# Rework of the attention output projection schedule and of the RMS-norm square sums: new PSUM banks, early partial accumulation, moved modulation chunks, vector-side accumulation of squares

A Trainium2 kernel in raw Bass, reviewed for correctness before it was run.

## The reference

~~~python
import jax, jax.numpy as jnp
from jax import lax
import numpy as np
D_MODEL = 1024
BATCH = 1
SEQ = 512
DEPTH = 2
N_HEADS = 16
HEAD_DIM = D_MODEL // N_HEADS
D_FF = -(-8 * D_MODEL // (3 * 256)) * 256
BLOCK_Q = 128
N_A = DEPTH // 2
N_B = DEPTH - N_A
EPS = 1e-6
kernel_name = "yoco_stickbreak_fox_adaln"
def rms_norm(x, g):
    xf = x.astype(jnp.float32)
    y = xf * lax.rsqrt(jnp.mean(xf * xf, axis=-1, keepdims=True) + EPS)
    return (y * g.astype(jnp.float32)).astype(x.dtype)
def modulate(h, shift, scale):
    return h * (1.0 + scale[:, None, :]) + shift[:, None, :]
def split_heads(t):
    b, s, _ = t.shape
    return t.reshape(b, s, N_HEADS, HEAD_DIM).transpose(0, 2, 1, 3)
def merge_heads(t):
    b, h, s, d = t.shape
    return t.transpose(0, 2, 1, 3).reshape(b, s, h * d)
def to_blocks(t):
    b, h, s = t.shape[:3]
    t = t.reshape((b, h, s // BLOCK_Q, BLOCK_Q) + t.shape[3:])
    return jnp.moveaxis(t, 2, 0)
def from_blocks(t):
    nb, b, h, bq, d = t.shape
    return jnp.moveaxis(t, 0, 2).reshape(b, h, nb * bq, d)
def stick_breaking_attention(q, k, v):
    s_len = q.shape[2]
    scale = HEAD_DIM ** -0.5
    kpos = jnp.arange(s_len)
    def block(args):
        qb, start = args
        z = jnp.einsum('bhqd,bhkd->bhqk', qb, k).astype(jnp.float32) * scale
        qpos = start + jnp.arange(BLOCK_Q)
        mask = kpos[None, :] < qpos[:, None]
        log_1m = jnp.where(mask, jax.nn.log_sigmoid(-z), 0.0)
        log_rest = lax.cumsum(log_1m, axis=3, reverse=True) - log_1m
        a = jnp.where(mask, jnp.exp(jax.nn.log_sigmoid(z) + log_rest), 0.0)
        return jnp.einsum('bhqk,bhkd->bhqd', a.astype(v.dtype), v)
    starts = jnp.arange(s_len // BLOCK_Q) * BLOCK_Q
    return from_blocks(lax.map(block, (to_blocks(q), starts)))
def forgetting_attention(q, k, v, fcum):
    s_len = q.shape[2]
    scale = HEAD_DIM ** -0.5
    kpos = jnp.arange(s_len)
    def block(args):
        qb, fq, start = args
        logit = jnp.einsum('bhqd,bhkd->bhqk', qb, k).astype(jnp.float32) * scale
        logit = logit + fq[..., :, None] - fcum[:, :, None, :]
        qpos = start + jnp.arange(BLOCK_Q)
        mask = kpos[None, :] <= qpos[:, None]
        p = jax.nn.softmax(jnp.where(mask, logit, -jnp.inf), axis=-1)
        return jnp.einsum('bhqk,bhkd->bhqd', p.astype(v.dtype), v)
    starts = jnp.arange(s_len // BLOCK_Q) * BLOCK_Q
    return from_blocks(lax.map(block, (to_blocks(q), to_blocks(fcum), starts)))
def swiglu(h, w_in, w_down):
    g, u = jnp.split(h @ w_in, 2, axis=-1)
    return (jax.nn.silu(g) * u) @ w_down
def setup_inputs(seed: int = 0) -> dict:
    key = jax.random.key(seed)
    ks = jax.random.split(key, 20)
    D, H, F, dh = D_MODEL, N_HEADS, D_FF, HEAD_DIM
    f32 = jnp.float32
    def w(k, shape, fan_in, mult=1.0):
        return jax.random.normal(k, shape, f32) * (mult * fan_in ** -0.5)
    def gain(k, shape):
        return 1.0 + 0.02 * jax.random.normal(k, shape, f32)
    return {
        "x": jax.random.normal(ks[0], (BATCH, SEQ, D), f32),
        "c": jax.random.normal(ks[1], (BATCH, D), f32),
        "ada_w": w(ks[2], (DEPTH, D, 6 * D), D, 0.5),
        "ada_b": 0.02 * jax.random.normal(ks[3], (DEPTH, 6 * D), f32),
        "norm_attn_g": gain(ks[4], (DEPTH, D)),
        "norm_ffn_g": gain(ks[5], (DEPTH, D)),
        "w_ffn_in": w(ks[6], (DEPTH, D, 2 * F), D),
        "w_ffn_down": w(ks[7], (DEPTH, F, D), F),
        "sb_w_qkv": w(ks[8], (N_A, D, 3 * D), D),
        "sb_w_o": w(ks[9], (N_A, D, D), D),
        "kv_ada_w": w(ks[10], (D, 2 * D), D, 0.5),
        "kv_ada_b": 0.02 * jax.random.normal(ks[11], (2 * D,), f32),
        "kv_norm_g": gain(ks[12], (D,)),
        "w_kvf": w(ks[13], (D, 2 * D + H), D),
        "b_f": jax.random.uniform(ks[14], (H,), f32, 1.0, 4.0),
        "k_norm_g": gain(ks[15], (dh,)),
        "fox_w_q": w(ks[16], (N_B, D, D), D),
        "q_norm_g": gain(ks[17], (N_B, dh)),
        "fox_w_o": w(ks[18], (N_B, D, D), D),
    }
def reference(x, c, ada_w, ada_b, norm_attn_g, norm_ffn_g, w_ffn_in, w_ffn_down,
              sb_w_qkv, sb_w_o, kv_ada_w, kv_ada_b, kv_norm_g, w_kvf, b_f,
              k_norm_g, fox_w_q, q_norm_g, fox_w_o):
    D = D_MODEL
    c_act = jax.nn.silu(c.astype(jnp.float32)).astype(x.dtype)
    k_sh = v_sh = fcum = None
    for layer in range(DEPTH):
        mod = c_act @ ada_w[layer] + ada_b[layer]
        sh_a, sc_a, g_a, sh_f, sc_f, g_f = jnp.split(mod, 6, axis=-1)
        if layer < N_A:
            h = modulate(rms_norm(x, norm_attn_g[layer]), sh_a, sc_a)
            q, k, v = jnp.split(h @ sb_w_qkv[layer], 3, axis=-1)
            o = stick_breaking_attention(split_heads(q), split_heads(k), split_heads(v))
            mix = merge_heads(o) @ sb_w_o[layer]
        else:
            if layer == N_A:
                kv_shift, kv_scale = jnp.split(c_act @ kv_ada_w + kv_ada_b, 2, axis=-1)
                hk = modulate(rms_norm(x, kv_norm_g), kv_shift, kv_scale)
                proj = hk @ w_kvf
                k_sh = rms_norm(split_heads(proj[..., :D]), k_norm_g)
                v_sh = split_heads(proj[..., D:2 * D])
                log_f = jax.nn.log_sigmoid(proj[..., 2 * D:].astype(jnp.float32) + b_f)
                fcum = lax.cumsum(log_f, axis=1).transpose(0, 2, 1)
            i = layer - N_A
            h = modulate(rms_norm(x, norm_attn_g[layer]), sh_a, sc_a)
            q = rms_norm(split_heads(h @ fox_w_q[i]), q_norm_g[i])
            o = forgetting_attention(q, k_sh, v_sh, fcum)
            mix = merge_heads(o) @ fox_w_o[i]
        x = x + g_a[:, None, :] * mix
        h = modulate(rms_norm(x, norm_ffn_g[layer]), sh_f, sc_f)
        x = x + g_f[:, None, :] * swiglu(h, w_ffn_in[layer], w_ffn_down[layer])
    return x
_drawn_inputs = setup_inputs
def setup_inputs(seed=0):
    import zlib
    import numpy as np
    out = dict(_drawn_inputs(seed))
    spreads = {}
    factors = {'norm_attn_g': 8.0,
     'norm_ffn_g': 6.88,
     'kv_ada_b': 8.0,
     'kv_norm_g': 8.0,
     'k_norm_g': 8.0,
     'q_norm_g': 8.0}
    for name, (base, spread) in spreads.items():
        noise = np.random.default_rng([zlib.crc32(name.encode()), seed]).standard_normal(out[name].shape)
        drawn = base * np.exp(spread * noise) if base else spread * noise
        out[name] = __import__('jax').numpy.asarray(drawn.astype(out[name].dtype))
    for name, factor in factors.items():
        out[name] = (out[name] * factor).astype(out[name].dtype)
    return out
~~~

## The kernel before

This version passed the check below.

Parts that the change does not touch are left out, as marked.

~~~python
from contextlib import ExitStack
import concourse.bass as bass
from concourse import mybir
F32 = mybir.dt.float32
F32R = mybir.dt.float32r
ACT = mybir.ActivationFunctionType
ALU = mybir.AluOpType
AX = mybir.AxisListType
P = 128
SLOTS = 3
EPS = 1e-6
NEG = -(2.0 ** 100)
EXP_LN_SET = 6
N_CONSTS = 20
def after(eng, sem, n):
    if not isinstance(n, int) or n > 0:
        eng.wait_ge(sem, n)
def build(nc, x, c, ada_w, ada_b, norm_attn_g, norm_ffn_g, w_ffn_in, w_ffn_down, sb_w_qkv, sb_w_o,
          kv_ada_w, kv_ada_b, kv_norm_g, w_kvf, b_f, k_norm_g, fox_w_q, q_norm_g, fox_w_o, out):
    _, S, D = x.shape
    FF = w_ffn_down.shape[1]
    H = b_f.shape[0]
    DH = D // H
    KT = D // P
    FT = FF // P
    TB = S // P
    NP = H // 2
    SPAN = [S - P * i for i in range(TB)]
    OFF = [sum(SPAN[:i]) for i in range(TB)]
    PK = sum(SPAN)
    AT = [slice(o, o + n) for o, n in zip(OFF, SPAN)]
    HB = 4
    U_O, U_F, U_D, U_L = 3 * NP, 3 * NP + KT, 3 * NP + KT + 2 * FT, 3 * NP + KT + 2 * FT + 3 * KT
    CH = 512
    M_SHA, M_SCA, M_GA, M_SHF, M_SCF, M_GF = [KT * i for i in range(6)]
    M_KVSH, M_KVSC, M_L1 = 6 * KT, 7 * KT, 8 * KT
    NM = 14 * KT
    G_ATT, G_FFN, G_KV, G_C, G_K, G_Q, G_BF = 0, 2 * KT, 4 * KT, 5 * KT, 6 * KT, 6 * KT + 1, 6 * KT + 2
    NG = 6 * KT + 3
    ADA_F = 4 + NP + 2
    ADA_D = ADA_F + FT // 3
    ADA_N = NM // (CH // P)
    assert ADA_D + KT - 1 == ADA_N
    HBASE = [0, KT, 2 * KT, 4 * KT]
    with ExitStack() as ctx:
        def sem(name):
            return ctx.enter_context(nc.semaphore(name))
        def sb(scope, name, shape, dt=F32):
            return scope.enter_context(nc.sbuf_tensor(name, shape, dt))
        bank = [ctx.enter_context(nc.psum_tensor(f"bank{i}", [P, 512], F32)) for i in range(8)]
        PA, PB = bank[0], bank[1]
        OB = bank[2:4]
        Z = bank[4:8]
        xT = sb(ctx, "xT", [P, KT, S])
        h_hi = sb(ctx, "h_hi", [P, KT, S], F32R)
        h_lo = sb(ctx, "h_lo", [P, KT, S], F32R)
        raw = sb(ctx, "raw", [P, SLOTS, 8, P])
        w_hi = sb(ctx, "w_hi", [P, SLOTS, 8, P], F32R)
        w_lo = sb(ctx, "w_lo", [P, SLOTS, 8, P], F32R)
        sq = sb(ctx, "sq", [P, 2, S])
        tmp = sb(ctx, "tmp", [P, 2, S])
        rstd = sb(ctx, "rstd", [P, S])
        ident = sb(ctx, "ident", [P, P])
# ... lines 64 to 79 left out
        fcum_dram = nc.dram_tensor("fcum_scratch", [2, H, S], F32, kind="Internal").ap()
# ... lines 81 to 132 left out
        ada_in = [sem(f"ada_in{i}") for i in range(4)]
        x_in, rows_in, wf_in, fcum_out = (sem(n) for n in ("x_in", "rows_in", "wf_in", "fcum_out"))
        out_done = [sem("out_done0"), sem("out_done1")]
        frow_in = [sem("frow_in0"), sem("frow_in1")]
        split_hi, split_lo, unit_used = sem("split_hi"), sem("split_lo"), sem("unit_used")
        consts, rows_zero, wf_zero = sem("consts"), sem("rows_zero"), sem("wf_zero")
        rows_T, cols_w, silu_c = sem("rows_T"), sem("cols_w"), sem("silu_c")
        x_T, x_ready = sem("x_T"), sem("x_ready")
        acc_step, mod_sum, mod_w, amod_w = sem("acc_step"), sem("mod_sum"), sem("mod_w"), sem("amod_w")
        sq_w, sq_sum, rs_ln, rs_w = sem("sq_w"), sem("sq_sum"), sem("rs_ln"), sem("rs_w")
        ht_w, hhi_w, hlo_w = sem("ht_w"), sem("hhi_w"), sem("hlo_w")
        wfs_hi, wfs_lo = sem("wfs_hi"), sem("wfs_lo")
        f_sum, f_y, f_act, f_dve, f_split = sem("f_sum"), sem("f_y"), sem("f_act"), sem("f_dve"), sem("f_split")
        qhi_w, khi_w, vhi_w = sem("qhi_w"), sem("khi_w"), sem("vhi_w")
        qlo_w, klo_w, vlo_w = sem("qlo_w"), sem("klo_w"), sem("vlo_w")
        vT_w, v_T = sem("vT_w"), sem("v_T")
        qk_sq, qk_sum, qk_ln, qk_rs, qk_n = sem("qk_sq"), sem("qk_sum"), sem("qk_ln"), sem("qk_rs"), sem("qk_n")
        z_sum, z_abs, z_exp, z_ln = sem("z_sum"), sem("z_abs"), sem("z_exp"), sem("z_ln")
        soft_w, softhi_w, softlo_w = sem("soft_w"), sem("softhi_w"), sem("softlo_w")
# ... lines 152 to 158 left out
        WQKV = [(ka(sb_w_qkv[0]), ka(sb_w_qkv[0]), ka(sb_w_qkv[0])), (ka(fox_w_q[0]), ka(w_kvf), ka(w_kvf))]
        CQKV = [(0, D, 2 * D), (0, 0, D)]
        WO = [ka(sb_w_o[0]), ka(fox_w_o[0])]
        DSL = bass.ds
        block = ctx.enter_context(nc.Block())
        @block.sync
        def _(sp):
            def load(u, src, nk=8):
                b, e = u
                after(sp, split_lo, b - 2 + 3 * e)
                sp.dma_start(raw[:, b % SLOTS, 0:nk, :], src).then_inc(raw_in[b % SLOTS], 16)
            sp.wait_ge(rows_zero, 1)
            rows = [(rows1, 0, ada_b[0]), (rows1, 6 * KT, kv_ada_b), (rows1, 8 * KT, ada_b[1]),
# ... lines 172 to 211 left out
        def _(pool):
# ... lines 213 to 263 left out
            def load_frow(s, p, static):
                for hb in range(2):
                    src = fcum_dram[:, 2 * p + hb, :] if static else \
                        fcum_dram[:, DSL(2 * p + hb, 1), :].rearrange("a b s -> a (b s)")
                    pool.dma_start(frow[32 * hb:32 * hb + 2, s, :].bitcast(F32), src).then_inc(frow_in[s], 16)
            load_frow(0, 0, True)
            load_frow(1, 1, True)
# ... lines 271 to 275 left out
        def _(pe):
            def mm(dst, w, m, start, stop):
                return nc.tensor.matmul(dst, w, m, start=start, stop=stop, skip_group_check=True)
            def passes(dst, wh, wl, xh, xl, start, stop):
                mm(dst, wh, xh, start, False)
                mm(dst, wh, xl, False, False)
                return mm(dst, wl, xh, False, stop)
            def unit(dst, u, xh, xl, nk=8, k0=0, start=True, stop=True, ready=None):
                b, e = u
                s = b % SLOTS
                after(pe, split_lo, b + 1 + 3 * e)
                for k in range(nk):
                    if ready:
                        ready(k0 + k)
                    last = passes(dst, w_hi[:, s, k, :], w_lo[:, s, k, :], xh[:, k0 + k, :], xl[:, k0 + k, :],
                                  start and k == 0, stop and k == nk - 1)
                last.then_inc(unit_used, 1)
            def together(units, ready):
                for _, u in units:
                    pe.wait_ge(split_lo, u + 1)
                for k in range(KT):
                    ready(k)
                    for dst, u in units:
                        last = passes(dst, w_hi[:, u % SLOTS, k, :], w_lo[:, u % SLOTS, k, :], h_hi[:, k, :],
                                      h_lo[:, k, :], k == 0, k == KT - 1)
                        if k == KT - 1:
                            last.then_inc(unit_used, 1)
            def modulation(ch, b):
                after(pe, acc_step, 8 * ch + 8)
                after(pe, mod_w, ch)
                for j in range(4):
                    last = mm(b[:, j:j + 1], acc[:, j * P:(j + 1) * P], ones[:, 0:1], j == 0, True)
                last.then_inc(mod_sum, 1)
            def square_sum(n, t, s, first=False, last=False):
                after(pe, sq_w, KT * n + t + 1)
                if first and n == 1:
                    pe.wait_ge(mod_w, NP + 4)
                mm(PA[:, :], ones[:, :], sq[:, s, :], first, last).then_inc(sq_sum, 1)
            def scores(l, p, s, h, hb, first=False):
                b = att[l]
                r = slice(DH * hb, DH * hb + DH)
                G = 8 * p + 4 * hb
                if hb == 0:
                    after(pe, qlo_w, NP * l + p + 1)
                    after(pe, klo_w, NP * l + p + 1)
                    if l == 1:
                        pe.wait_ge(frow_in[s], 32 * (h + 1))
                        if first:
                            pe.wait_ge(vlo_w, NP + 1)
                for i in range(HB):
                    if l == 0:
                        after(pe, phi_w, G + i - 3)
                        n = SPAN[i]
                        passes(Z[i][:, 0:n], b["k_hi"][r, s, i * P:(i + 1) * P], b["k_lo"][r, s, i * P:(i + 1) * P],
                               b["q_hi"][r, s, i * P:S], b["q_lo"][r, s, i * P:S], True, False)
                        mm(Z[i][:, 0:P], ident_r[:, :], maskS_r[:, :], False, True).then_inc(z_sum, 1)
                    else:
                        after(pe, plo_w, 8 * NP + G + i - 3)
# ... lines 334 to 336 left out
                        mm(Z[i][:, 0:n], ones_r[32 * hb:32 * hb + 2, :], frow[32 * hb:32 * hb + 2, s, 0:n], False, False)
                        mm(Z[i][:, n - P:n], ident_r[:, :], maskF_r[:, :], False, True).then_inc(z_sum, 1)
            def middle(l, p, hb):
                G = 8 * p + 4 * hb
# ... lines 341 to 358 left out
            def weigh(l, p, s, hb):
                b = att[l]
                G = 8 * p + 4 * hb
# ... lines 362 to 377 left out
            def sum_q(l, p):
                if l == 1:
                    after(pe, qk_sq, 2 * p + 1)
                    after(pe, vlo_w, NP * l + p)
                    mm(PB[:, :], headones[:, :], sq[:, 0, :], True, True).then_inc(qk_sum, 1)
            def project_k(l, p):
                if l == 0:
# ... lines 385 to 389 left out
            def sum_k(l, p):
                if l == 1:
                    after(pe, qk_sq, 2 * p + 2)
                    after(pe, qk_n, 2 * p + 1)
                    mm(PA[:, :], headones[:, :], sq[:, 0, :], True, True).then_inc(qk_sum, 1)
            def project_v(l, p):
                if l == 0:
                    after(pe, qlo_w, p + 1)
                    unit(PA[:, :], (U_L * l + 2, p), h_hi, h_lo)
                else:
                    after(pe, qk_ln, 2 * p + 2)
                    unit(PA[:, :], (U_L * l + 2, p), hk_hi, hk_lo)
            def transpose_v(l, p, b=PB):
                after(pe, vT_w, NP * l + p + 1)
                if b is PB:
                    after(pe, qk_n if l else klo_w, 2 * p + 2 if l else p + 1)
                for i in range(TB):
                    last = nc.tensor.transpose(b[:, i * P:(i + 1) * P], sq[:, 1, i * P:(i + 1) * P], ident[:, :])
                last.then_inc(v_T, 1)
            def step(l, p, s, h, first=False, last=False):
                scores(l, p, s, h, 0, first)
                if not first:
                    weigh(l, p - 1, 1 - s, 1)
                if not last:
                    project_q(l, p + 1)
                middle(l, p, 0)
                if not last:
                    sum_q(l, p + 1)
                    project_k(l, p + 1)
                scores(l, p, s, h, 1)
                if not last:
                    sum_k(l, p + 1)
                weigh(l, p, s, 0)
                if not last:
                    project_v(l, p + 1)
                middle(l, p, 1)
                if not last:
                    transpose_v(l, p + 1)
                if l == 0:
                    modulation(p + 4, PA)
            pe.wait_ge(consts, N_CONSTS)
            pe.wait_ge(rows_in, 16 * 14)
            nc.tensor.transpose(Z[0][:, 0:NM], rows1[0:NM, :], ident[0:NM, 0:NM]).then_inc(rows_T, 1)
            nc.tensor.transpose(Z[1][:, 0:NG], rows2[0:NG, :], ident[0:NG, 0:NG]).then_inc(rows_T, 1)
            pe.wait_ge(x_in, 16)
            for t in range(KT):
                after(pe, x_ready, t - 1)
                for b in range(TB):
                    last = nc.tensor.transpose(OB[t % 2][:, b * P:(b + 1) * P], x_nat[:, b, t * P:(t + 1) * P],
                                               ident[:, :])
                last.then_inc(x_T, 1)
            for t in range(KT):
                square_sum(0, t, t % 2, t == 0, t == KT - 1)
            for ch in range(4):
                modulation(ch, PB)
            for l in range(2):
                base = U_L * l
                hb0, hb1 = HBASE[2 * l], HBASE[2 * l + 1]
                if l == 0:
                    pe.wait_ge(mod_w, 4)
                    together([(PA[:, :], 0), (PB[:, :], 1)], lambda k: pe.wait_ge(hlo_w, k + 1))
                    project_v(0, 0)
                    transpose_v(0, 0)
                else:
                    pe.wait_ge(wfs_lo, 1)
                    pe.wait_ge(split_lo, base + 1)
                    pe.wait_ge(mod_w, ADA_N)
                    dst = ((OB[0], wf_hi, wf_lo), (PB, w_hi[:, base % SLOTS], w_lo[:, base % SLOTS]))
                    for k in range(KT):
                        pe.wait_ge(hlo_w, hb0 + k + 1)
                        for b, (bk, wh, wl) in enumerate(dst):
                            last = passes(bk[:, :], wh[:, k, :], wl[:, k, :], hk_hi[:, k, :], hk_lo[:, k, :],
                                          k == 0, k == KT - 1)
                            if k == KT - 1:
                                last.then_inc(unit_used if b else f_sum, 1)
                    unit(Z[2][:, :], (base + 1, 0), hk_hi, hk_lo)
                    pe.wait_ge(qk_sq, 1)
                    mm(Z[0][:, :], headones[:, :], sq[:, 0, :], True, True).then_inc(qk_sum, 1)
                    transpose_v(1, 0, Z[3])
                    unit(PA[:, :], (base + 2, 0), h_hi, h_lo, ready=lambda k: pe.wait_ge(hlo_w, hb0 + KT + k + 1))
                    pe.wait_ge(qk_sq, 2)
                    mm(Z[1][:, :], headones[:, :], sq[:, 0, :], True, True).then_inc(qk_sum, 1)
                step(l, 0, 0, 0, first=True)
                with pe.Fori(0, NP // 2 - 1) as i:
                    step(l, 2 * i + 1, 1, i)
                    step(l, 2 * i + 2, 0, i + 1)
                step(l, NP - 1, 1, NP // 2 - 1, last=True)
                weigh(l, NP - 1, 1, 1)
                o_hi, o_lo = att[l]["o_hi"], att[l]["o_lo"]
                for t in range(KT):
                    if t >= 3:
                        pe.wait_ge(x_ready, KT * (2 * l + 1) + t - 2)
                    unit(Z[t % 3][:, :], (base + U_O + t, 0), o_hi, o_lo,
                         ready=(lambda k: pe.wait_ge(olo_w, 2 * NP * l + 2 * (k + 1))) if t == 0 else None)
                    if t > 0:
                        square_sum(2 * l + 1, t - 1, (t - 1) % 2, t == 1)
                    if l == 0 and t in (3, 6):
                        modulation(12 + t // 6, PB)
                square_sum(2 * l + 1, KT - 1, (KT - 1) % 2, last=True)
                def feed(u, e, r, free, ch=None):
                    after(pe, m_w, free)
                    unit(bank[2 + 2 * r][:, :], (u, e), h_hi, h_lo)
                    if ch is not None:
                        modulation(ch, PB)
                    unit(bank[3 + 2 * r][:, :], (u + 1, e), h_hi, h_lo)
                def feed3(i):
                    for r in range(3):
                        feed(base + U_F + 2 + 2 * r, 2 * i, r, FT * l + 3 * i + max(r - 1, 0),
                             ch=i + ADA_F if l == 0 and r == 2 else None)
                together([(bank[6][:, :], base + U_F), (bank[7][:, :], base + U_F + 1)],
                         lambda k: pe.wait_ge(hlo_w, hb1 + k + 1))
                feed3(0)
                with pe.Fori(1, FT // 3) as i:
                    feed3(i)
                m_hi, m_lo = mid[l]
                def down(t, s, first=False):
                    if not first:
                        pe.wait_ge(x_ready, KT * (2 * l + 2) + t - 1)
                    for j, (k0, k1) in enumerate(((0, 8), (8, 16), (16, FT))):
                        if l == 0 and j == 1 and not (first and s == 0):
                            modulation(t + ADA_D - 1, PB)
                        unit(bank[2 + s][:, :], (base + U_D + j, t), m_hi, m_lo, k1 - k0, k0, j == 0, j == 2,
                             ready=(lambda k: pe.wait_ge(mlo_w, FT * l + k + 1)) if first else None)
                down(0, 0, True)
                down(1, 1, True)
                if l == 0:
                    square_sum(2, 0, 0, first=True)
                with pe.Fori(1, KT // 2) as i:
                    down(2 * i, 0)
                    if l == 0:
                        square_sum(2, 2 * i - 1, 1)
                    down(2 * i + 1, 1)
                    if l == 0:
                        square_sum(2, 2 * i, 0)
                if l == 0:
                    square_sum(2, KT - 1, 1, last=True)
            pe.wait_ge(x_ready, KT * 5)
            for k in range(2 * TB):
                after(pe, y_w, k - 3)
                for j in range(4):
                    t = 4 * (k % 2) + j
                    last = nc.tensor.transpose(Z[k % 4][:, j * P:(j + 1) * P], xT[:, t, (k // 2) * P:(k // 2 + 1) * P],
                                               ident[:, :])
                last.then_inc(y_T, 1)
        @block.scalar
        def _(act):
            A = nc.scalar.activation
            def exp_ln_tables():
                act.add_instruction(mybir.InstLoadActFuncSet(name=nc.get_next_instruction_name(),
                                                             act_func_set_id=EXP_LN_SET, ins=[], outs=[]))
            def split(u):
                b, e = u
                s = b % SLOTS
                after(act, unit_used, b - 2 + 3 * e)
                after(act, raw_in[s], 16 * (b // SLOTS + 1 + e))
                nc.scalar.copy(w_hi[:, s, :, :], raw[:, s, :, :]).then_inc(split_hi, 1)
            def square(n, t, s):
                after(act, x_ready, KT * n + t + 1)
                after(act, sq_sum, KT * n + t - 1)
                A(sq[:, s, :], xT[:, t, :], ACT.Square).then_inc(sq_w, 1)
            def norm(n, between=None):
                act.wait_ge(sq_sum, KT * (n + 1))
                A(rstd[:, :], PA[:, :], ACT.Ln, bias=epsc[:, 0:1], scale=1.0 / D).then_inc(rs_ln, 1)
                act.wait_ge(rs_ln, n + 1)
                A(rstd[:, :], rstd[:, :], ACT.Exp, scale=-0.5).then_inc(rs_w, 1)
                sets = {0: [(M_SHA, h_hi)], 1: [(M_SHF, h_hi)], 2: [(M_KVSH, hk_hi), (M_L1 + M_SHA, h_hi)],
                        3: [(M_L1 + M_SHF, h_hi)]}[n]
                for m, (sh, hi) in enumerate(sets):
                    for t in range(KT):
                        act.wait_ge(ht_w, HBASE[n] + KT * m + t + 1)
                        A(hi[:, t, :], tmp[:, t % 2, :], ACT.Identity,
# ... lines 561 to 563 left out
            def chain(l, p, hb):
                G = 8 * p + 4 * hb
# ... lines 566 to 583 left out
            def soft_highs(l, p, hb):
                G = 8 * p + 4 * hb
# ... lines 586 to 589 left out
            def weights(l, p, hb):
                G = 8 * p + 4 * hb
# ... lines 592 to 676 left out
            for l in range(2):
# ... lines 678 to 692 left out
                else:
# ... lines 694 to 724 left out
                    act.wait_ge(v_T, NP + 1)
                    nc.scalar.copy(att[1]["v_hi"][:, 0, :], Z[3][:, :]).then_inc(vhi_w, 1)
                    act.wait_ge(qk_sum, 2)
                    A(rstd[:, :], Z[1][:, :], ACT.Ln, bias=epsc[:, 0:1], scale=1.0 / DH).then_inc(qk_ln, 1)
# ... lines 729 to 731 left out
                    act.wait_ge(qk_n, 2)
                    nc.scalar.copy(att[1]["q_hi"][:, 0, :], tmp[:, 0, :]).then_inc(qhi_w, 1)
                    split((base + 1, 1))
                    split((base + 2, 1))
# ... lines 736 to 745 left out
                def feed(u, e, n, r):
# ... lines 747 to 754 left out
                    dst = dst[:, f, :] if isinstance(f, int) else dst[:, DSL(f, 1), :].rearrange("q a s -> q (a s)")
                    nc.scalar.copy(dst, b).then_inc(mhi_w, 1)
                    split((u + 4, e))
                def feed3(i):
                    for r in range(3):
                        feed(base + U_F + 2 + 2 * r, 2 * i, FT * l + 3 * i + 1 + r, r)
                feed(base + U_F, 0, FT * l, 2)
                feed3(0)
                with act.Fori(1, FT // 3) as i:
                    feed3(i)
                def down(t, s, more=3):
                    for j in range(more):
                        split((base + U_D + 3 + j, t))
                    if l == 0:
                        after(act, x_ready, KT * 2 + t + 1)
                        after(act, sq_sum, KT * 2 + t - 1)
                        src = xT[:, t, :] if isinstance(t, int) else xT[:, DSL(t, 1), :].rearrange("q a s -> q (a s)")
                        A(sq[:, s, :], src, ACT.Square).then_inc(sq_w, 1)
                with act.Fori(0, KT // 2 - 1) as i:
                    down(2 * i, 0)
                    down(2 * i + 1, 1)
                down(KT - 2, 0)
                down(KT - 1, 1, more=3 if l == 0 else 0)
        @block.vector
        def _(dve):
            V = nc.vector
            def split(u):
                b, e = u
                s = b % SLOTS
                after(dve, split_hi, b + 1 + 3 * e)
                V.tensor_tensor(w_lo[:, s, :, :], raw[:, s, :, :], w_hi[:, s, :, :].bitcast(F32),
                                ALU.subtract).then_inc(split_lo, 1)
            def lo(dst, v, hi):
                return V.tensor_tensor(dst, v, hi.bitcast(F32), ALU.subtract)
            def ada_chunk(ch, parts=range(4)):
                for o in range(2 * parts[0], 2 * parts[-1] + 2):
                    r, k = o // 2, o % 2
# ... lines 792 to 794 left out
                    if o == 0:
                        after(dve, mod_sum, ch)
                        V.tensor_scalar(acc[:, :], ada[:, r, k, :], cc, None, ALU.mult).then_inc(acc_step, 1)
                    else:
                        after(dve, acc_step, 8 * ch + o)
                        V.scalar_tensor_tensor(acc[:, :], ada[:, r, k, :], cc, acc[:, :], ALU.mult,
                                               ALU.add).then_inc(acc_step, 1)
            def mods_out(ch, b):
                after(dve, mod_sum, ch + 1)
                o = slice(4 * ch, 4 * ch + 4) if isinstance(ch, int) else DSL(4 * ch, 4)
                V.tensor_tensor(mods[:, o], b[:, 0:4], mod_bias[:, o], ALU.add).then_inc(mod_w, 1)
            def gain(j, sc, g):
                V.scalar_tensor_tensor(amod[:, j, :], mods[:, sc:sc + KT], 1.0, gains[:, g:g + KT], ALU.add,
                                       ALU.mult).then_inc(amod_w, 1)
            def norm(n, between=None):
                sets = {0: [(0, M_SHA, h_hi, h_lo)], 1: [(1, M_SHF, h_hi, h_lo)],
                        2: [(3, M_KVSH, hk_hi, hk_lo), (2, M_L1 + M_SHA, h_hi, h_lo)],
                        3: [(4, M_L1 + M_SHF, h_hi, h_lo)]}[n]
                dve.wait_ge(rs_w, n + 1)
                def modulated(m, t):
                    if KT * m + t >= 2:
# ... lines 816 to 818 left out
                def low(m, t):
                    _, sh, hi, lo_ = sets[m]
                    dve.wait_ge(hhi_w, HBASE[n] + KT * m + t + 1)
                    V.scalar_tensor_tensor(lo_[:, t, :], tmp[:, t % 2, :], mods[:, sh + t:sh + t + 1],
                                           hi[:, t, :].bitcast(F32), ALU.add, ALU.subtract).then_inc(hlo_w, 1)
                order = [(m, t) for m in range(len(sets)) for t in range(KT)]
                modulated(*order[0])
                for a, b in zip(order, order[1:] + [None]):
                    if b:
                        modulated(*b)
                    low(*a)
                    if a[0] == 1:
                        between(a[1])
            def add_x(stage, t, src, unit_n, g):
                after(dve, unit_used, unit_n)
                if isinstance(t, int):
                    d, gc = xT[:, t, :], mods[:, g + t:g + t + 1]
                else:
                    d, gc = xT[:, DSL(t, 1), :].rearrange("q a s -> q (a s)"), mods[:, DSL(t + g, 1)]
                V.scalar_tensor_tensor(d, src, gc, d, ALU.mult, ALU.add).then_inc(x_ready, 1)
            def chain(l, p, hb):
                G = 8 * p + 4 * hb
                if l == 0:
                    for i in range(HB):
                        after(dve, z_ln, G + i + 1)
                        V.scalar_tensor_tensor(soft[:, AT[i]], Z[i][:, 0:SPAN[i]], 0.0, soft[:, AT[i]], ALU.max,
                                               ALU.add).then_inc(soft_w, 1)
                    for i in range(HB):
                        after(dve, softhi_w, G + i + 1)
                        lo(soft_lo[:, AT[i]], soft[:, AT[i]], soft_hi[:, AT[i]]).then_inc(softlo_w, 1)
                else:
# ... lines 850 to 852 left out
                    after(dve, max_w, G + HB)
                    V.tensor_scalar(stat[:, 1, :], stat[:, 0, :], -1.0, None, ALU.mult).then_inc(negmax_w, 1)
                    after(dve, p_exp, G + HB)
                    V.reciprocal(stat[:, 3, :], stat[:, 2, :]).then_inc(inv_w, 1)
                    after(dve, inv_w, 2 * p + hb + 1)
                    for i in range(HB):
                        o = P * (i * (i + 1) // 2)
                        V.tensor_scalar(prob[:, o:o + P * (i + 1)], prob[:, o:o + P * (i + 1)], stat[:, 3, i:i + 1],
                                        None, ALU.mult).then_inc(p_norm, 1)
            def weights(l, p, hb):
                G = 8 * p + 4 * hb
                b = att[l]
                for i in range(HB):
                    after(dve, phi_w, 8 * NP * l + G + i + 1)
                    src = Z[i][:, 0:SPAN[i]] if l else wgt[:, AT[i]]
                    lo(b["p_lo"][:, AT[i]], src, b["p_hi"][:, AT[i]]).then_inc(plo_w, 1)
            def out_lo(l, p, hb):
                r = slice(DH * hb, DH * hb + DH)
# ... lines 871 to 889 left out
            def k_last(l, p, s):
                b = att[l]
                if l == 0:
                    after(dve, khi_w, p + 1)
                    lo(b["k_lo"][:, s, :], PB[:, :], b["k_hi"][:, s, :]).then_inc(klo_w, 1)
                else:
                    after(dve, qk_rs, 2 * p + 2)
                    V.scalar_tensor_tensor(tmp[:, 1, :], PB[:, :], gains[:, G_K:G_K + 1], rstd[:, :], ALU.mult,
                                           ALU.mult).then_inc(qk_n, 1)
                    after(dve, khi_w, NP + p + 1)
                    lo(b["k_lo"][:, s, :], tmp[:, 1, :], b["k_hi"][:, s, :]).then_inc(klo_w, 1)
            def v_last(l, p, s):
                after(dve, vhi_w, NP * l + p + 1)
                lo(att[l]["v_lo"][:, s, :], PB[:, :], att[l]["v_hi"][:, s, :]).then_inc(vlo_w, 1)
            def step(l, p, s, first=False, last=False):
                base = U_L * l
# ... lines 906 to 926 left out
                    k_last(l, p + 1, 1 - s)
                out_lo(l, p, 0)
                if not last and l == 1:
                    split((base + 1, p + 2))
                ada_part(3)
                weights(l, p, 1)
                if not last:
                    v_last(l, p + 1, 1 - s)
                    split((base + 2, p + 2))
                if l == 0:
                    mods_out(p + 4, PA)
            dve.wait_ge(rows_T, 2)
            V.tensor_copy(mod_bias[:, :], Z[0][:, 0:NM]).then_inc(cols_w, 1)
            V.tensor_copy(gains[:, :], Z[1][:, 0:NG]).then_inc(cols_w, 1)
            dve.wait_ge(silu_c, 1)
            dve.wait_ge(cols_w, 2)
            V.tensor_scalar(cact[:, 0, :], cact[:, 0, :], 1.0, None, ALU.add).then_inc(silu_c, 1)
            dve.wait_ge(silu_c, 2)
            V.reciprocal(cact[:, 0, :], cact[:, 0, :]).then_inc(silu_c, 1)
            dve.wait_ge(silu_c, 3)
            V.tensor_tensor(cact[:, 1, :], cact[:, 0, :], gains[:, G_C:G_C + KT], ALU.mult).then_inc(silu_c, 1)
            V.tensor_scalar(gains[:, G_Q:G_Q + 1], gains[:, G_Q:G_Q + 1], DH ** -0.5, None, ALU.mult).then_inc(silu_c, 1)
            for t in range(KT):
                dve.wait_ge(x_T, t + 1)
                V.tensor_copy(xT[:, t, :], OB[t % 2][:, :]).then_inc(x_ready, 1)
            dve.wait_ge(silu_c, 5)
            for ch in range(4):
                ada_chunk(ch)
                mods_out(ch, PB)
            for j in range(3):
                split((j, 0))
            dve.wait_ge(mod_w, 4)
            gain(0, M_SCA, G_ATT)
            dve.wait_ge(amod_w, 1)
            for l in range(2):
# ... lines 962 to 970 left out
                else:
                    def between(t):
                        if t == 0:
                            dve.wait_ge(f_sum, 1)
                            V.tensor_scalar(f_relu, OB[0][0:H, :], gains[0:H, G_BF:G_BF + 1], None,
                                            ALU.add).then_inc(f_y, 1)
                        if t == 1:
                            dve.wait_ge(f_act, 1)
                            V.tensor_scalar(f_relu, f_relu, -1.0, 0.0, ALU.mult, ALU.max).then_inc(f_dve, 1)
                        if t == 3:
                            dve.wait_ge(f_act, 3)
                            dve.wait_ge(f_dve, 1)
                            V.tensor_tensor_scan(f_relu, f_relu, f_soft, 0.0, ALU.add, ALU.add).then_inc(f_dve, 1)
                        if t == 5:
                            dve.wait_ge(f_act, 4)
# ... lines 986 to 992 left out
                    dve.wait_ge(khi_w, NP + 1)
                    lo(att[1]["k_lo"][:, 0, :], tmp[:, 1, :], att[1]["k_hi"][:, 0, :]).then_inc(klo_w, 1)
                    dve.wait_ge(vhi_w, NP + 1)
                    lo(att[1]["v_lo"][:, 0, :], Z[3][:, :], att[1]["v_hi"][:, 0, :]).then_inc(vlo_w, 1)
                    dve.wait_ge(qk_rs, 2)
                    V.scalar_tensor_tensor(tmp[:, 0, :], PA[:, :], gains[:, G_Q:G_Q + 1], rstd[:, :], ALU.mult,
                                           ALU.mult).then_inc(qk_n, 1)
                    dve.wait_ge(qhi_w, NP + 1)
                    lo(att[1]["q_lo"][:, 0, :], tmp[:, 0, :], att[1]["q_hi"][:, 0, :]).then_inc(qlo_w, 1)
                    for j in range(3):
                        split((base + j, 1))
                step(l, 0, 0, first=True)
                with dve.Fori(0, NP // 2 - 1) as i:
                    step(l, 2 * i + 1, 1)
                    step(l, 2 * i + 2, 0)
                step(l, NP - 1, 1, last=True)
                out_lo(l, NP - 1, 1)
                ml = M_L1 * l
                for t in range(KT):
                    add_x(2 * l + 1, t, Z[t % 3][:, :], base + U_O + t + 1, ml + M_GA)
                    split((base + U_O + 3 + t, 0))
                    if l == 0 and t in (2, 5):
                        ada_chunk(12 + t // 5)
                    if l == 0 and t in (3, 6):
                        mods_out(12 + t // 6, PB)
                if l == 0:
                    gain(1, M_SCF, G_FFN)
                    dve.wait_ge(amod_w, 2)
                norm(2 * l + 1)
                def feed(u, e, n, r, ch=None):
                    b = (tmp[:, 0, :], tmp[:, 1, :], sq[:, 0, :])[r]
                    split((u + 3, e))
                    after(dve, silu_w, n + 1)
                    after(dve, unit_used, u + 2 + 3 * e)
# ... lines 1027 to 1040 left out
                        mods_out(ch, PB)
                def feed3(i):
                    for r in range(3):
                        feed(base + U_F + 2 + 2 * r, 2 * i, FT * l + 3 * i + 1 + r, r,
                             i + ADA_F if l == 0 else None)
                feed(base + U_F, 0, FT * l, 2)
                feed3(0)
                with dve.Fori(1, FT // 3) as i:
                    feed3(i)
                def down(t, s, more=3, take=True, make=True):
                    for j in range(min(more, 2)):
                        split((base + U_D + 3 + j, t))
                    if l == 0 and take:
                        mods_out(t + ADA_D - 1, PB)
                    if l == 0 and make:
                        ada_chunk(t + ADA_D)
                    add_x(2 * l + 2, t, bank[2 + s][:, :], base + U_D + 3 + 3 * t, ml + M_GF)
                    if more == 3:
                        split((base + U_D + 5, t))
                down(0, 0, take=False)
                with dve.Fori(0, KT // 2 - 1) as i:
                    down(2 * i + 1, 1)
                    down(2 * i + 2, 0)
                down(KT - 1, 1, more=3 if l == 0 else 0, make=False)
                if l == 0:
                    dve.wait_ge(wfs_hi, 1)
                    lo(wf_lo[:, :, 0:H], wf_raw[:, :, :], wf_hi[:, :, 0:H]).then_inc(wfs_lo, 1)
                    dve.wait_ge(mod_w, ADA_N)
                    gain(2, M_L1 + M_SCA, G_ATT + KT)
                    gain(3, M_KVSC, G_KV)
                    gain(4, M_L1 + M_SCF, G_FFN + KT)
                    dve.wait_ge(amod_w, 5)
            for k in range(2 * TB):
# ... lines 1074 to 1078 left out
_NAMES = ["x", "c", "ada_w", "ada_b", "norm_attn_g", "norm_ffn_g", "w_ffn_in", "w_ffn_down", "sb_w_qkv", "sb_w_o",
          "kv_ada_w", "kv_ada_b", "kv_norm_g", "w_kvf", "b_f", "k_norm_g", "fox_w_q", "q_norm_g", "fox_w_o"]
def kernel(**inputs):
# ... lines 1082 to 1086 left out
    aps = [nc.dram_tensor(n, arrays[n].shape, F32, kind="ExternalInput").ap() for n in _NAMES]
    res = nc.dram_tensor("result", arrays["x"].shape, F32, kind="ExternalOutput").ap()
# ... lines 1089 to 1091 left out
~~~

## The change

The output projection starts inside the last attention step. Its first two units accumulate the finished head pairs into the idle banks PA and PB. For every norm but the first, the squares are now summed on the vector engine into `tmp[:, 0, :]`, so the tensor engine needs two ones-matmuls per norm instead of eight. Modulation chunk 11 moves out of the last step into the projection loop, because PA is now busy, and chunks 11 to 13 go through PB. The down-projection loops are peeled so that tile 0 can write its square straight into the accumulator.

~~~diff
--- before.py
+++ after.py
@@ -50,8 +50,9 @@
         bank = [ctx.enter_context(nc.psum_tensor(f"bank{i}", [P, 512], F32)) for i in range(8)]
         PA, PB = bank[0], bank[1]
         OB = bank[2:4]
         Z = bank[4:8]
+        MIX_BANK = [PA, PB, Z[2], Z[0], Z[1], Z[2], Z[0], Z[1]]
         xT = sb(ctx, "xT", [P, KT, S])
         h_hi = sb(ctx, "h_hi", [P, KT, S], F32R)
         h_lo = sb(ctx, "h_lo", [P, KT, S], F32R)
         raw = sb(ctx, "raw", [P, SLOTS, 8, P])
@@ -138,9 +139,9 @@
         consts, rows_zero, wf_zero = sem("consts"), sem("rows_zero"), sem("wf_zero")
         rows_T, cols_w, silu_c = sem("rows_T"), sem("cols_w"), sem("silu_c")
         x_T, x_ready = sem("x_T"), sem("x_ready")
         acc_step, mod_sum, mod_w, amod_w = sem("acc_step"), sem("mod_sum"), sem("mod_w"), sem("amod_w")
-        sq_w, sq_sum, rs_ln, rs_w = sem("sq_w"), sem("sq_sum"), sem("rs_ln"), sem("rs_w")
+        sq_w, sq_acc, sq_sum, rs_ln, rs_w = sem("sq_w"), sem("sq_acc"), sem("sq_sum"), sem("rs_ln"), sem("rs_w")
         ht_w, hhi_w, hlo_w = sem("ht_w"), sem("hhi_w"), sem("hlo_w")
         wfs_hi, wfs_lo = sem("wfs_hi"), sem("wfs_lo")
         f_sum, f_y, f_act, f_dve, f_split = sem("f_sum"), sem("f_y"), sem("f_act"), sem("f_dve"), sem("f_split")
         qhi_w, khi_w, vhi_w = sem("qhi_w"), sem("khi_w"), sem("vhi_w")
@@ -305,13 +306,13 @@
                 after(pe, mod_w, ch)
                 for j in range(4):
                     last = mm(b[:, j:j + 1], acc[:, j * P:(j + 1) * P], ones[:, 0:1], j == 0, True)
                 last.then_inc(mod_sum, 1)
-            def square_sum(n, t, s, first=False, last=False):
-                after(pe, sq_w, KT * n + t + 1)
-                if first and n == 1:
-                    pe.wait_ge(mod_w, NP + 4)
-                mm(PA[:, :], ones[:, :], sq[:, s, :], first, last).then_inc(sq_sum, 1)
+            def sum_squares(n):
+                pe.wait_ge(sq_acc, (KT - 2) * n)
+                mm(PA[:, :], ones[:, :], tmp[:, 0, :], True, False)
+                pe.wait_ge(sq_w, KT * (n + 1))
+                mm(PA[:, :], ones[:, :], sq[:, 1, :], False, True).then_inc(sq_sum, 1)
             def scores(l, p, s, h, hb, first=False):
                 b = att[l]
                 r = slice(DH * hb, DH * hb + DH)
                 G = 8 * p + 4 * hb
@@ -405,16 +406,40 @@
                     after(pe, qk_n if l else klo_w, 2 * p + 2 if l else p + 1)
                 for i in range(TB):
                     last = nc.tensor.transpose(b[:, i * P:(i + 1) * P], sq[:, 1, i * P:(i + 1) * P], ident[:, :])
                 last.then_inc(v_T, 1)
+            def mix(l, t, k0, k1):
+                u = U_L * l + U_O + t
+                if k0 == 0:
+                    pe.wait_ge(split_lo, u + 1)
+                    if t == 0:
+                        after(pe, vT_w, NP * (l + 1))
+                        if l == 0:
+                            pe.wait_ge(mod_w, NP + 3)
+                    elif t == 1:
+                        pe.wait_ge(vlo_w, NP * (l + 1))
+                    elif t > 4:
+                        pe.wait_ge(x_ready, KT * (2 * l + 1) + t - 2)
+                b, s = MIX_BANK[t], u % SLOTS
+                for k in range(k0, k1):
+                    if t == 0:
+                        pe.wait_ge(olo_w, 2 * NP * l + 2 * (k + 1))
+                    last = passes(b[:, :], w_hi[:, s, k, :], w_lo[:, s, k, :], att[l]["o_hi"][:, k, :],
+                                  att[l]["o_lo"][:, k, :], k == 0, k == KT - 1)
+                if k1 == KT:
+                    last.then_inc(unit_used, 1)
             def step(l, p, s, h, first=False, last=False):
                 scores(l, p, s, h, 0, first)
                 if not first:
                     weigh(l, p - 1, 1 - s, 1)
-                if not last:
+                if last:
+                    mix(l, 0, 0, NP - 2)
+                else:
                     project_q(l, p + 1)
                 middle(l, p, 0)
-                if not last:
+                if last:
+                    mix(l, 1, 0, NP - 2)
+                else:
                     sum_q(l, p + 1)
                     project_k(l, p + 1)
                 scores(l, p, s, h, 1)
                 if not last:
@@ -424,10 +449,10 @@
                     project_v(l, p + 1)
                 middle(l, p, 1)
                 if not last:
                     transpose_v(l, p + 1)
-                if l == 0:
-                    modulation(p + 4, PA)
+                    if l == 0:
+                        modulation(p + 4, PA)
             pe.wait_ge(consts, N_CONSTS)
             pe.wait_ge(rows_in, 16 * 14)
             nc.tensor.transpose(Z[0][:, 0:NM], rows1[0:NM, :], ident[0:NM, 0:NM]).then_inc(rows_T, 1)
             nc.tensor.transpose(Z[1][:, 0:NG], rows2[0:NG, :], ident[0:NG, 0:NG]).then_inc(rows_T, 1)
@@ -438,9 +463,10 @@
                     last = nc.tensor.transpose(OB[t % 2][:, b * P:(b + 1) * P], x_nat[:, b, t * P:(t + 1) * P],
                                                ident[:, :])
                 last.then_inc(x_T, 1)
             for t in range(KT):
-                square_sum(0, t, t % 2, t == 0, t == KT - 1)
+                pe.wait_ge(sq_w, t + 1)
+                mm(PA[:, :], ones[:, :], sq[:, t % 2, :], t == 0, t == KT - 1).then_inc(sq_sum, 1)
             for ch in range(4):
                 modulation(ch, PB)
             for l in range(2):
                 base = U_L * l
@@ -474,19 +500,20 @@
                     step(l, 2 * i + 1, 1, i)
                     step(l, 2 * i + 2, 0, i + 1)
                 step(l, NP - 1, 1, NP // 2 - 1, last=True)
                 weigh(l, NP - 1, 1, 1)
-                o_hi, o_lo = att[l]["o_hi"], att[l]["o_lo"]
-                for t in range(KT):
-                    if t >= 3:
-                        pe.wait_ge(x_ready, KT * (2 * l + 1) + t - 2)
-                    unit(Z[t % 3][:, :], (base + U_O + t, 0), o_hi, o_lo,
-                         ready=(lambda k: pe.wait_ge(olo_w, 2 * NP * l + 2 * (k + 1))) if t == 0 else None)
-                    if t > 0:
-                        square_sum(2 * l + 1, t - 1, (t - 1) % 2, t == 1)
-                    if l == 0 and t in (3, 6):
-                        modulation(12 + t // 6, PB)
-                square_sum(2 * l + 1, KT - 1, (KT - 1) % 2, last=True)
+                mix(l, 0, NP - 2, NP - 1)
+                mix(l, 1, NP - 2, NP - 1)
+                mix(l, 0, NP - 1, NP)
+                mix(l, 2, 0, NP - 1)
+                mix(l, 1, NP - 1, NP)
+                mix(l, 2, NP - 1, NP)
+                for t in range(3, KT):
+                    if l == 0 and t in (3, 5, 7):
+                        pe.wait_ge(x_ready, KT + 2)
+                        modulation(NP + 3 + t // 2 - 1, PB)
+                    mix(l, t, 0, KT)
+                sum_squares(2 * l + 1)
                 def feed(u, e, r, free, ch=None):
                     after(pe, m_w, free)
                     unit(bank[2 + 2 * r][:, :], (u, e), h_hi, h_lo)
                     if ch is not None:
@@ -505,25 +532,19 @@
                 def down(t, s, first=False):
                     if not first:
                         pe.wait_ge(x_ready, KT * (2 * l + 2) + t - 1)
                     for j, (k0, k1) in enumerate(((0, 8), (8, 16), (16, FT))):
-                        if l == 0 and j == 1 and not (first and s == 0):
+                        if l == 0 and j == 1 and not first:
                             modulation(t + ADA_D - 1, PB)
                         unit(bank[2 + s][:, :], (base + U_D + j, t), m_hi, m_lo, k1 - k0, k0, j == 0, j == 2,
                              ready=(lambda k: pe.wait_ge(mlo_w, FT * l + k + 1)) if first else None)
                 down(0, 0, True)
-                down(1, 1, True)
-                if l == 0:
-                    square_sum(2, 0, 0, first=True)
-                with pe.Fori(1, KT // 2) as i:
-                    down(2 * i, 0)
-                    if l == 0:
-                        square_sum(2, 2 * i - 1, 1)
+                with pe.Fori(0, KT // 2 - 1) as i:
                     down(2 * i + 1, 1)
-                    if l == 0:
-                        square_sum(2, 2 * i, 0)
-                if l == 0:
-                    square_sum(2, KT - 1, 1, last=True)
+                    down(2 * i + 2, 0)
+                down(KT - 1, 1)
+                if l == 0:
+                    sum_squares(2)
             pe.wait_ge(x_ready, KT * 5)
             for k in range(2 * TB):
                 after(pe, y_w, k - 3)
                 for j in range(4):
@@ -544,12 +565,17 @@
                 after(act, raw_in[s], 16 * (b // SLOTS + 1 + e))
                 nc.scalar.copy(w_hi[:, s, :, :], raw[:, s, :, :]).then_inc(split_hi, 1)
             def square(n, t, s):
                 after(act, x_ready, KT * n + t + 1)
-                after(act, sq_sum, KT * n + t - 1)
-                A(sq[:, s, :], xT[:, t, :], ACT.Square).then_inc(sq_w, 1)
+                if n == 0:
+                    after(act, sq_sum, t - 1)
+                elif not isinstance(t, int) or t > 2:
+                    act.wait_ge(sq_acc, (KT - 2) * (n - 1) + t - 2)
+                src = xT[:, t, :] if isinstance(t, int) else xT[:, DSL(t, 1), :].rearrange("q a s -> q (a s)")
+                dst = tmp[:, 0, :] if n > 0 and isinstance(t, int) and t == 0 else sq[:, s, :]
+                A(dst, src, ACT.Square).then_inc(sq_w, 1)
             def norm(n, between=None):
-                act.wait_ge(sq_sum, KT * (n + 1))
+                act.wait_ge(sq_sum, KT + n)
                 A(rstd[:, :], PA[:, :], ACT.Ln, bias=epsc[:, 0:1], scale=1.0 / D).then_inc(rs_ln, 1)
                 act.wait_ge(rs_ln, n + 1)
                 A(rstd[:, :], rstd[:, :], ACT.Exp, scale=-0.5).then_inc(rs_w, 1)
                 sets = {0: [(M_SHA, h_hi)], 1: [(M_SHF, h_hi)], 2: [(M_KVSH, hk_hi), (M_L1 + M_SHA, h_hi)],
@@ -765,16 +791,13 @@
                 def down(t, s, more=3):
                     for j in range(more):
                         split((base + U_D + 3 + j, t))
                     if l == 0:
-                        after(act, x_ready, KT * 2 + t + 1)
-                        after(act, sq_sum, KT * 2 + t - 1)
-                        src = xT[:, t, :] if isinstance(t, int) else xT[:, DSL(t, 1), :].rearrange("q a s -> q (a s)")
-                        A(sq[:, s, :], src, ACT.Square).then_inc(sq_w, 1)
+                        square(2, t, s)
+                down(0, 0)
                 with act.Fori(0, KT // 2 - 1) as i:
-                    down(2 * i, 0)
                     down(2 * i + 1, 1)
-                down(KT - 2, 0)
+                    down(2 * i + 2, 0)
                 down(KT - 1, 1, more=3 if l == 0 else 0)
         @block.vector
         def _(dve):
             V = nc.vector
@@ -828,8 +851,13 @@
                         modulated(*b)
                     low(*a)
                     if a[0] == 1:
                         between(a[1])
+            def add_squares(n, t, s):
+                after(dve, sq_w, KT * n + t + 1)
+                if not isinstance(t, int) or t > 1:
+                    dve.wait_ge(sq_acc, (KT - 2) * (n - 1) + t - 1)
+                V.tensor_tensor(tmp[:, 0, :], tmp[:, 0, :], sq[:, s, :], ALU.add).then_inc(sq_acc, 1)
             def add_x(stage, t, src, unit_n, g):
                 after(dve, unit_used, unit_n)
                 if isinstance(t, int):
                     d, gc = xT[:, t, :], mods[:, g + t:g + t + 1]
@@ -932,10 +960,10 @@
                 weights(l, p, 1)
                 if not last:
                     v_last(l, p + 1, 1 - s)
                     split((base + 2, p + 2))
-                if l == 0:
-                    mods_out(p + 4, PA)
+                    if l == 0:
+                        mods_out(p + 4, PA)
             dve.wait_ge(rows_T, 2)
             V.tensor_copy(mod_bias[:, :], Z[0][:, 0:NM]).then_inc(cols_w, 1)
             V.tensor_copy(gains[:, :], Z[1][:, 0:NG]).then_inc(cols_w, 1)
             dve.wait_ge(silu_c, 1)
@@ -1008,14 +1036,16 @@
                 step(l, NP - 1, 1, last=True)
                 out_lo(l, NP - 1, 1)
                 ml = M_L1 * l
                 for t in range(KT):
-                    add_x(2 * l + 1, t, Z[t % 3][:, :], base + U_O + t + 1, ml + M_GA)
+                    add_x(2 * l + 1, t, MIX_BANK[t][:, :], base + U_O + t + 1, ml + M_GA)
                     split((base + U_O + 3 + t, 0))
-                    if l == 0 and t in (2, 5):
-                        ada_chunk(12 + t // 5)
-                    if l == 0 and t in (3, 6):
-                        mods_out(12 + t // 6, PB)
+                    if 0 < t < KT - 1:
+                        add_squares(2 * l + 1, t, t % 2)
+                    if l == 0 and t in (2, 4, 6):
+                        mods_out(NP + 2 + t // 2, PB)
+                        if t < 6:
+                            ada_chunk(NP + 3 + t // 2)
                 if l == 0:
                     gain(1, M_SCF, G_FFN)
                     dve.wait_ge(amod_w, 2)
                 norm(2 * l + 1)
@@ -1046,9 +1076,9 @@
                 feed(base + U_F, 0, FT * l, 2)
                 feed3(0)
                 with dve.Fori(1, FT // 3) as i:
                     feed3(i)
-                def down(t, s, more=3, take=True, make=True):
+                def down(t, s, more=3, take=True, make=True, add=True):
                     for j in range(min(more, 2)):
                         split((base + U_D + 3 + j, t))
                     if l == 0 and take:
                         mods_out(t + ADA_D - 1, PB)
@@ -1056,13 +1086,15 @@
                         ada_chunk(t + ADA_D)
                     add_x(2 * l + 2, t, bank[2 + s][:, :], base + U_D + 3 + 3 * t, ml + M_GF)
                     if more == 3:
                         split((base + U_D + 5, t))
-                down(0, 0, take=False)
+                    if l == 0 and add:
+                        add_squares(2, t, s)
+                down(0, 0, take=False, add=False)
                 with dve.Fori(0, KT // 2 - 1) as i:
                     down(2 * i + 1, 1)
                     down(2 * i + 2, 0)
-                down(KT - 1, 1, more=3 if l == 0 else 0, make=False)
+                down(KT - 1, 1, more=3 if l == 0 else 0, make=False, add=False)
                 if l == 0:
                     dve.wait_ge(wfs_hi, 1)
                     lo(wf_lo[:, :, 0:H], wf_raw[:, :, :], wf_hi[:, :, 0:H]).then_inc(wfs_lo, 1)
                     dve.wait_ge(mod_w, ADA_N)
~~~

## The check

The check is the build for the chip, then a run in the instruction-level simulator with its race detector on. The run must end, and the outputs must be finite and agree with the reference within bounds. The ways it can end:

A. it passes
B. a data race: two accesses to the same memory (SBUF, PSUM or DRAM) that nothing orders, a PSUM bank conflict among them
C. a semaphore race: a wait that different increments can meet, or an increment or clear that is not ordered with a wait and can change what the wait sees
D. deadlock or hang: instructions wait on each other for ever, whether the build finds the cycle, the simulator stops, or the run times out
E. NaN or inf turns up in an output or on the way
F. wrong values: finite, but they differ from the reference by more than the check allows
G. a read of memory that was never written or still holds another tile's data, or an access out of bounds
H. the build refuses the kernel: no space, an operand or instruction that the hardware rules do not allow, or a check of the builder such as low-precision accumulation
I. the chip stops the program with an error

## The review, before the run

Sizes: KT = 8, NP = 8, FT = 22, U_O = 24, U_D = 76, U_L = 100.

**PA and PB taken early.** `mix(l, 0, 0, NP - 2)` stands where `project_q(8)` would be.
- PA's last readers are the V copy (`vT_w`, 8 per layer) and, for l = 0, `mods_out(10, PA)`. The latter is increment 4 + 7 = 11, and `pe.wait_ge(mod_w, NP + 3)` is 11.
- PB's last readers are v_hi, then v_lo. `vlo_w >= NP * (l + 1)` covers both, since the v_lo subtraction waits for `vhi_w`.
- In the last step the other visible PA/PB writers are under `if not last`, the moved `modulation(p + 4, PA)` included.
- The unseen bodies of `middle` and `weigh` must stay on Z and OB. The guards and sources shown agree with that.

**Weights and heads.** Units 24 to 26 are split in step 6 as `(base + j, p + 2)`, so the `split_lo` waits can be met. Heads k < 6 need `olo_w` up to 12, which is reached in step 6. Units finish in the order 0, 1, 2, so `unit_used` still counts in order. The slot of unit 24 is rewritten only after `unit_used >= 25`.

**Z banks.** Mix 2, 3 and 4 follow `weigh(l, 7, 1, 1)`, which follows the last `plo_w`. Mix 5, 6 and 7 reuse the banks of 2, 3 and 4. `x_ready >= KT*(2l+1) + t - 2` demands add_x 2, 3 and 4 respectively, which is exact.

**Modulation.** PE issues chunks 11, 12 and 13 at t = 3, 5, 7. DVE takes them at t = 2, 4, 6, and makes chunks 12 and 13 at t = 2 and 4.
- At t = 3 PE needs `acc_step` 96 (step 7), `mod_w` 11 and `x_ready` 10. None depends on DVE's blocked `mods_out(11)`.
- At t = 5 `acc_step` 104 comes from DVE's t = 2, and at t = 7 112 comes from t = 4. There is no cycle.
- `x_ready >= KT + 2` also frees PB from `add_x(1, 1)`.

**Square sums.** `sq_acc` rises by six per norm (t = 1 to 6), so 6, 12, 18 match `(KT - 2) * n`.
- `sq_w` reaches 16, 24, 32.
- `sq_sum` is 8 and then one each, matching `KT + n`.
- Square t rewrites the slot of t - 2 after `sq_acc` counts t - 2. In the register loop t = 1 and 2 ask for 5 and 6, already reached.
- Tile 7 sits in `sq[:, 1, :]`, which `sum_squares` reads.
- Tile 0 is a Python int on ACT in all three norms, so it always initialises `tmp`.

**tmp and sq reuse.** The feed phase uses `tmp` and `sq[:, 0, :]` as SwiGLU buffers. `square(2, 0)` waits for `x_ready` 17, hence down(0), hence all 22 `mlo_w`. The norm's later writes to `tmp` follow `sq_sum`, then `rs_w`, so PE has read it.

**Down loops.** Tiles 0, 1..6, 7 are covered once on each engine. For t = 1 PE waits for `x_ready` 16, already true, and bank 3 is free because down(0) waited for every `mlo_w`. Chunks 21 to 27 still pair with t = 1 to 7.

**PSUM flags.** The Trainium skill's "PSUM — Partial Sum Buffer" page says a first matmul clears written bits for its bank and quadrants only. The PA, PB and Z[2] groups interleave in separate banks, so no group loses its partial sum.

**Numerics and build.** Same products, fp32 adds, no new buffer, one more semaphore.

**Least trust.** The unseen ada loader is the weakest place. Chunk 13 is now consumed at t = 4 instead of t = 5. If its DMA were queued behind the load of unit 35, which needs `split_lo` 33, the loader and DVE would block each other. A prefetch after chunk 12's parts are consumed, the usual form with four part semaphores, does not. The second doubt is an unseen wait on the old `sq_sum` count.

Chances: A 76%, B 7%, C 2%, D 7%, E 1%, F 4%, G 1%, H 1%, I 1%.

Forecast: A

## The result

The version passed the check.

## Why

The run passed. The counts below use KT = 8, NP = 8, FT = 22. They explain the pass; no run with a part left out is shown.

**PA and PB.** `mix(l, 0, 0, NP - 2)` opens PA inside the last step.
- Before that, `after(pe, vT_w, NP * (l + 1))` covers the V copy. In layer 0, `pe.wait_ge(mod_w, NP + 3)` asks for 11, the increment of `mods_out(10, PA)`.
- PB is opened after `vlo_w` reaches `NP * (l + 1)`.
- `modulation(p + 4, PA)` now stands under `if not last`. Had it stayed in the last step, its `j == 0` start would have fallen on PA's open group. That would have overwritten four columns of partial sums and let the next matmul of the group replace the other columns instead of adding to them. Not run.

**Heads.** Only unit 0 waits on `olo_w`. Each range of unit 1 or 2 is issued after unit 0 has passed the heads it reads: `mix(l, 1, NP - 2, NP - 1)` follows `mix(l, 0, NP - 2, NP - 1)`, and `mix(l, 2, 0, NP - 1)` follows `mix(l, 0, NP - 1, NP)`, which needed `olo_w` 16 in layer 0. In the code shown, swapping the first pair would put unit 1's read of head pair 6 ahead of unit 0's wait for it. Swapping the second would not, since `mix(l, 2, 0, NP - 1)` reads pairs 0 to 6 and unit 0 has already waited for pair 6.

**Chunks 11 to 13.** On DVE, `mods_out(11)` sits at t = 2, after `add_x` 2 and before `add_x` 3. On PE, `modulation(11)` sits at t = 3, behind `pe.wait_ge(x_ready, KT + 2)`. That asks for 10, given by `add_x` 0 and 1, both earlier on DVE, so PE goes on and DVE is released. A wait for 12 there would have deadlocked: `add_x` 3 stands behind `mods_out(11)`, which needs that very matmul. Not run. Chunks 12 and 13 are made at t = 2 and 4, before PE uses them at t = 5 and 7.

**Z banks.** Mix 5, 6 and 7 reuse the banks of 2, 3 and 4. For layer 0 the waits are 11, 12 and 13, the counts after `add_x` 2, 3 and 4.

**Square sums.** `add_squares` runs for t = 1 to 6, so `sq_acc` rises by six per norm: 6, 12, 18, as `(KT - 2) * n` asks. Only norms 1 to 3 use it, with one `sq_sum` each after norm 0's eight, so `act.wait_ge(sq_sum, KT + n)` meets 9, 10, 11. Keeping `KT * (n + 1)` would have waited for 16 and hung.

Slot reuse holds: from t = 3 on, square t waits until tile t - 2 has been added (tile 0 goes to `tmp`, so t = 2 has no earlier tile in its slot), and `sq[:, 1, :]` keeps tile 7 for the second matmul. The norm's rewrite of `tmp` follows `sq_sum` through `rs_w`.

PA is safe for `sum_squares` in norms 1 and 3. DVE reads PA in the projection's `add_x` 0 before that norm's first `add_squares`, and the first matmul waits for the sixth. In norm 2 the last reader of PA in the code shown is norm 1's Ln, which comes before `rs_w` and so before the `hlo_w` that PE waited for.

**Peeled tile 0.** The destination is `tmp` only where `isinstance(t, int) and t == 0`. ACT therefore calls `down(0, 0)` outside its loop. Inside a register loop, tile 0 would have gone to `sq`, and `tmp` would have kept SwiGLU data. DVE and PE are peeled the same way, so tiles 0, 1 to 6 and 7 run once each. Chunks 21 to 27 still pair with t = 1 to 7.

**Not settled.** The bodies of `middle` and `weigh`, ACT's projection loop and the ada loader are left out above. That they leave PA and PB alone in the last step, call `square` in matching order and deliver chunk 13 in time follows only from the pass. Whether the change is faster was not measured.

## On a chip

A simulator pass leaves open how the denser sharing of PA and PB behaves on silicon. The Trainium skill's "PSUM — Partial Sum Buffer" page says two engines meeting in one bank and quadrant raise an error and can corrupt data, so the chip relies on the same semaphore waits. No chip run or timing is shown.

## The review in hindsight

The forecast was right. The deciding step was tracing PE and DVE together through the projection loop: it showed that `pe.wait_ge(x_ready, KT + 2)` needs only `add_x` 0 and 1, while DVE blocks at t = 2. The count of `sq_acc` at six per norm and the check that tile 0 is a Python int on ACT closed two other risks. The code shows the latter only for norm 2; ACT's projection loop is left out, so for norms 1 and 3 it was inferred.

Two small gaps remain. The review checked `olo_w` only for k < 6. It did not say that units 1 and 2 have no `olo_w` wait and lean on the issue order after unit 0. Nor did it discuss PA's return to `sum_squares` once the old `mod_w` guard was gone. The projection's `add_x` 0 reading PA on DVE ahead of that norm's first `add_squares` answers that.

The place named as least trusted, the ada loader, was a fair doubt, and the pass removed it.

## What to carry to other kernels

When an accumulation group is opened early in a bank that used to be idle, list the bank's last readers, check that the opening matmul waits for them, and look for any other matmul into that bank while the group is open. The Trainium skill's "PSUM — Partial Sum Buffer" page says a second group start in the same bank and quadrant clears the first group's written bits without any error.

When increments per phase change, recount every wait on that semaphore, and check that peeled loops agree on every engine. When work moves between two in-order engines, walk both sequences and check that no wait asks for something the other engine reaches only after a block that work behind this very wait must release.
